# A change to a kernel

A Trainium2 kernel in raw Bass. Each change is traced through the code before it is run; then its result is given, and at the end why.

## The inputs

From the reference program:

~~~python
D_MODEL = 1024
BATCH = 1
SEQ = 128
DEPTH = 2
DEC_BATCH = 1
DEC_SEQ = 128
PAST_LEN = 128
GRID_W = 64
HEAD_DIM = 64
N_MOD = 6
RMS_EPS = 1e-6
N_ATTN_LAYERS = (DEPTH + 1) // 2
N_REC_LAYERS = DEPTH // 2
A_HEADS = D_MODEL // (2 * HEAD_DIM)
A_KV_HEADS = A_HEADS // 4
WINDOW = 128
ROPE_BASE = 10000.0
QBLK = 128
B_HEADS = D_MODEL // (2 * HEAD_DIM)
NA_ROWS = 8
NA_COLS = 16
C_DIM = D_MODEL // 2
C_SHORT = 3
C_EMB = 33
C_FFN = 64
HYENA_MIN_DECAY = math.log(1e-2) / 1.5
HYENA_MAX_DECAY = math.log(1e-2) / 0.3
D_KDIM = 128
D_VDIM = 128
D_HEADS = (D_MODEL // 2) // D_VDIM
D_CHUNK = 32
N_EXPERTS = 64
TOP_K = 8
D_EXPERT = 256
D_SHARED = 256
ROUTE_SCALE = 2.5
MOE_BLK = 128
A_Q = A_HEADS * HEAD_DIM
A_KV = A_KV_HEADS * HEAD_DIM
B_W = B_HEADS * HEAD_DIM
ATTN_SPLITS = (A_Q, A_KV, A_KV, B_W, B_W, B_W)
ATTN_IN = A_Q + 2 * A_KV + 3 * B_W
D_KTOT = D_HEADS * D_KDIM
D_VTOT = D_HEADS * D_VDIM
REC_SPLITS = (3 * C_DIM, D_KTOT, D_KTOT, D_KTOT, D_VTOT, D_VTOT)
~~~

The reference program's inputs, by name, type and shape:

~~~text
x_prompt: float32 [1, 128, 1024]
x_sample: float32 [1, 128, 1024]
cache_a_k: float32 [1, 1, 128, 2, 64]
cache_a_v: float32 [1, 1, 128, 2, 64]
cache_b_k: float32 [1, 1, 128, 8, 64]
cache_b_v: float32 [1, 1, 128, 8, 64]
state_d_fwd: float32 [1, 1, 4, 128, 128]
state_d_bwd: float32 [1, 1, 4, 128, 128]
c: float32 [1, 1024]
c_ctx: float32 [1024]
w_ada: float32 [2, 1024, 6144]
b_ada: float32 [2, 6144]
norm_mix: float32 [2, 1024]
norm_ffn: float32 [2, 1024]
w_in_attn: float32 [1, 1024, 2304]
w_out_attn: float32 [1, 1024, 1024]
sink_a: float32 [1, 8]
rpb_b: float32 [1, 8, 15, 31]
w_in_rec: float32 [1, 1024, 4096]
w_out_rec: float32 [1, 1024, 1024]
conv_w: float32 [1, 3, 1536]
conv_b: float32 [1, 1536]
filt_w1: float32 [1, 33, 64]
filt_b1: float32 [1, 64]
filt_w2: float32 [1, 64, 64]
filt_b2: float32 [1, 64]
filt_w3: float32 [1, 64, 64]
filt_b3: float32 [1, 64]
filt_freq: float32 [1, 64]
filt_w4: float32 [1, 64, 1024]
d_skip: float32 [1, 512]
lb_fwd: float32 [2, 512]
lb_bwd: float32 [2, 512]
norm_d: float32 [1, 128]
w_router: float32 [2, 1024, 64]
router_bias: float32 [2, 64]
w_gate: float32 [2, 64, 1024, 256]
w_up: float32 [2, 64, 1024, 256]
w_down: float32 [2, 64, 256, 1024]
ws_gate: float32 [2, 1024, 256]
ws_up: float32 [2, 1024, 256]
ws_down: float32 [2, 256, 1024]
final_norm: float32 [1024]
~~~

## The kernel

This version passes the check below. Parts that the changes do not touch are left out, as marked.

~~~python
from contextlib import ExitStack
import math
import numpy as np
import concourse.bass as bass
from concourse import mybir
F32 = mybir.dt.float32
BF16 = mybir.dt.bfloat16
I32 = mybir.dt.int32
U8 = mybir.dt.uint8
U32 = mybir.dt.uint32
ALU = mybir.AluOpType
ACT = mybir.ActivationFunctionType
AX = mybir.AxisListType.X
P = 128
D = 1024
KC = D // P
G = 2
NT = 4
ROWS = P // NT
N_MOD = 6
EPS = 1e-6
NE, FE = 64, 256
HD = 64
ATTN_IN, REC_IN = 2304, 4096
QA, KA, VA, QB, KB, VB = 0, 512, 640, 768, 1280, 1792
CQ, CF, CI, CG = 1536, 2048, 3072, 3584
GRID_W, NA_COLS = 64, 16
NHD = 4
LEVELS = [64, 32, 16, 8, 4, 2, 1]
MAGIC = 1.5 * 2.0 ** 23
TWO_PI = 2.0 * math.pi
PI_1, PI_2 = 6.28125, 0.0019350051879882812
PI_3 = TWO_PI - PI_1 - PI_2
BIG = 1e30
CAP = 64
NX = 2
NU_E = NE + NX
NP = NU_E // 2
U = 4
V = U // 2
def constants():
    t = np.arange(P)
    out = {}
    out["ident"] = np.eye(P)
    def exponents(back):
        u, x = t[:, None], t[None, :]
        if back:
            u, x = P - 1 - u, P - 1 - x
        blocks = []
        for m in LEVELS:
            mid = (x // (2 * m)) * 2 * m + m
            blocks.append(np.where((x // m) % 2 == 1, (u >= mid) & (u <= x), (u > x) & (u < mid)))
        blocks.append(u <= x)
        return np.concatenate(blocks, axis=1)
# ... lines 55 to 95 left out
def trunk_kernel(nc, A, out, place):
    stages = []
    ADA = [[("ada", 0), ("ada", 1), ("ada", 2), ("filt", 0), ("ada", 3), ("filt", 1), ("ada", 4), ("filt", 2), ("ada", 5),
# ... lines 99 to 124 left out
    UNITS = [(0, True, hk, 0, 4) for hk in range(2)] + [(0, False, r, 0, 4) for r in range(2)]
    UNITS += [(1, True, hk, b, 2) for hk in range(2) for b in (0, 2)]
    UNITS += [(1, False, r, b, 2) for r in range(2) for b in (0, 2)]
    NU = len(UNITS)
    ATT = []
# ... lines 130 to 133 left out
    AJ = {k: J["att"] + i for i, k in enumerate(ATT)}
    ctx = ExitStack()
    with ctx:
        def sb(name, shape, dt=F32):
            return ctx.enter_context(nc.sbuf_tensor(name, shape, dt))
        def sem(name):
            return ctx.enter_context(nc.semaphore(name))
# ... lines 141 to 144 left out
        xn = sb("xn", [P, G, D])
# ... lines 146 to 150 left out
        wk = big[:, 20480:32768]
# ... lines 152 to 154 left out
        mod = sb("mod", [P, 4, KC, G])
        gain = sb("gain", [P, 4, KC])
        wr = sb("wr", [P, KC, NE])
        rbias = sb("rbias", [P, 2, NE])
        rt = sb("rt", [P, G, 2, NE])
        sel = sb("sel", [P, G, NE])
        s1 = sb("s1", [P, G, NU_E])
        gx = sb("gx", [P, G, NU_E])
        rkg = sb("rkg", [P, G, NU_E, 4], BF16)
        cnt = sb("cnt", [P, NE])
        top = sb("top", [P, 8])
        onehot = sb("onehot", [P, 2, G, 2, CAP], BF16)
        back = sb("back", [P, G * P], BF16)
        sl = sb("sl", [P, 2])
        eint = sb("eint", [P, NX], I32)
        flagi = sb("flagi", [P, 1], I32)
        st = sb("st", [P, 32])
        sink = sb("sink", [P, 8])
        att_st = sb("att_st", [P, NU, 6, 4])
        fsm = sb("fsm", [64, 4])
        nd = sb("nd", [P, P])
        banks = [ctx.enter_context(nc.psum_tensor(f"bank{i}", [P, 512], F32)) for i in range(8)]
        def cs(name, a=0, n=None):
            lo, hi = place[name]
            return cst[:, lo + a:(lo + a + n if n is not None else hi)]
        ident = cs("ident")
        adarow = wk[:, 0:6144]
# ... lines 182 to 190 left out
        PQA, PQB, SQA, SQR, SQB, PKB, SKB, CKB, PKA, SKA, CKA = 0, 4, 8, 12, 16, 20, 24, 28, 32, 33, 34
# ... lines 192 to 205 left out
        E = wk[:, 0:8192].rearrange("p (r h l t) -> p r h l t", r=2, h=NHD, l=8)
        glaT = wk[:, 8192:10240].rearrange("p (a h t) -> p a h t", a=4, h=NHD)
        accS = wk[:, 10240:10752].rearrange("p (h t) -> p h t", h=NHD)
        ob = wk[:, 10752:11264].rearrange("p (h t) -> p h t", h=NHD)
        S0 = wk[:, 11264:12288].rearrange("p (r h v) -> p r h v", r=2, h=NHD)
        QK = hT[:, :, :].rearrange("p (b a h) t -> p b a (h t)", b=2, a=2)
        gu_slot = [big[:, k * 4096:(k + 1) * 4096].rearrange("p (a c f) -> p a c f", a=2, c=KC) for k in range(U)]
        d_slot = [big[:, 16384 + k * 2048:16384 + (k + 1) * 2048].rearrange("p (c n) -> p c n", c=2) for k in range(U)]
        xb = wk[:, 4096:7168].bitcast(BF16).rearrange("p (g a c t) -> p g a c t", g=G, a=3, c=KC)
        hg = wk[:, 7168:7168 + 2 * KC * P].rearrange("p (b c t) -> p b c t", b=2, c=KC)
        sgs = wk[:, 9216:9472]
        hid = wk[:, 9472:9728].rearrange("p (f j) -> p f j", f=2)
        hsT = wk[:, 9728:9984].rearrange("p (f t) -> p f t", f=2)
        ysp = wk[:, 9984:11520].bitcast(BF16).rearrange("p (a n) -> p a n", a=3)
        key = wk[:, 11520:11712]
        pick = wk[:, 11712:12096].rearrange("p (r k e) -> p r k e", r=NX, k=3)
        pe1 = wk[:, 12096:12224].rearrange("p (r e) -> p r e", r=NX)
        split = xn
        prod = xn[:, 1, 0:2 * NX * NE].rearrange("p (r g e) -> p r g e", r=NX, g=G)
        rem = xn[:, 0, :]
        hbd = wk[:, 9984:10496]
        sgd = wk[:, 10496:11008]
        fin = wk[:, 0:2048].rearrange("p (g n) -> p g n", g=G)
        fng = wk[:, 2048:3072]
        mm_done = sem("mm_done")
        ev_done = sem("ev_done")
        cst_in = sem("cst_in")
        x_in = sem("x_in")
        small_in = sem("small_in")
        cvec_in = sem("cvec_in")
        bada_in = sem("bada_in")
        wt_in = [sem(f"wt_in{s}") for s in range(3)]
# ... lines 238 to 250 left out
        mod_ready, row_zero = sem("mod_ready"), sem("row_zero")
        ssq_ready, ms_ready, rt_ready = sem("ssq_ready"), sem("ms_ready"), sem("rt_ready")
        xn_ready, x_ready = sem("xn_ready"), sem("x_ready")
        rot_ready, nab_ready = sem("rot_ready"), sem("nab_ready")
        negm_ready, exp_ready, o_ready = sem("negm_ready"), sem("exp_ready"), sem("o_ready")
        split_ready, tok_ready, mask_ready = sem("split_ready"), sem("tok_ready"), sem("mask_ready")
        sh_gu, sh_sg, sh_h, sh_y = (sem(f"sh_{k}") for k in ("gu", "sg", "h", "y"))
        oh_ready, rk_ready = sem("oh_ready"), sem("rk_ready")
        hga_filled, hga_ev, hgb_filled, hgb_ev = sem("hga_filled"), sem("hga_ev"), sem("hgb_filled"), sem("hgb_ev")
        gu_done, sg_ready, hid_step, h_ready = sem("gu_done"), sem("sg_ready"), sem("hid_step"), sem("h_ready")
        t_done, hsT_ready, sl_ready = sem("t_done"), sem("hsT_ready"), sem("sl_ready")
        y_filled = sem("y_filled")
        y1_ready, r_ready, y2_ready, ysp_ready = sem("y1_ready"), sem("r_ready"), sem("y2_ready"), sem("ysp_ready")
        c_done, acc_read = sem("c_done"), sem("acc_read")
        flag_ready, res_ready, sh_step = sem("flag_ready"), sem("res_ready"), sem("sh_step")
        OV = [{k: sem(f"over{l}_{k}") for k in ("in", "gu", "sg", "step", "h", "y", "add")} for l in range(2)]
        farg_ready = sem("farg_ready")
        hf_ready = sem("hf_ready")
        shf_free, z_ready, y_spec_ready = sem("shf_free"), sem("z_ready"), sem("y_spec_ready")
        hy_done = sem("hy_done")
        lbd_ready, lb_ready, sg3_ready, f_ready, lf_ready, q_ready = (
            sem("lbd_ready"), sem("lb_ready"), sem("sg3_ready"), sem("f_ready"), sem("lf_ready"), sem("q_ready"))
        k_ready, qk_ready, qc_ready, ko_ready = sem("k_ready"), sem("qk_ready"), sem("qc_ready"), sem("ko_ready")
        oss_ready, oms_ready, g_ready = sem("oss_ready"), sem("oms_ready"), sem("g_ready")
        def cols(w, n):
            v = w.rearrange("(p c) n -> p c n", c=KC)
            return [v[:, :, i:min(i + 512, n)] for i in range(0, n, 512)]
# ... lines 278 to 290 left out
        def slot(n):
            return wring[:, n % 3, :].rearrange("p (c n) -> p c n", c=KC)[:, :, 0:order[n].shape[2]]
        def tile_ready(eng, n):
            eng.wait_ge(wt_in[n % 3], 16 * (n // 3 + 1))
        MB = [[banks[(J[f"pos{l}"] + 1 + i) % 8] for i in range(8)] for l in range(2)]
        ACC = [MB[l][3:7] for l in range(2)]
        GUB = [MB[l][0] for l in range(2)]
        TB = [MB[l][1] for l in range(2)]
        YB = [(MB[l][2], MB[l][7]) for l in range(2)]
        def after(eng, s, n):
            if not isinstance(n, int) or n > 0:
                eng.wait_ge(s, n)
        def fill(pe, j):
            if j >= 8:
                pe.wait_ge(ev_done, j - 7)
            return banks[j % 8]
        def take(eng, j):
            eng.wait_ge(mm_done, j + 1)
            if j:
                eng.wait_ge(ev_done, j)
            return banks[j % 8]
        def drained(eng, j):
            eng.wait_ge(ev_done, j + 1)
        def decayed(eng, lev, which, parts):
            m = LEVELS[lev - 1]
            def par(v, k):
                return v.rearrange("p h (b r m) -> p h b r m", r=2, m=m)[:, :, :, k, :]
            dst = QK[:, lev % 2, which, :].rearrange("p (h t) -> p h t", h=NHD)
            for src, r, k in parts:
                ins = eng.tensor_tensor(par(dst, k), par(glaT[:, src], k), par(E[:, r, :, lev - 1, :], k), ALU.mult)
            return ins
        block = ctx.enter_context(nc.Block())
        @block.sync
        def _(sp):
            sp.dma_start(cvec[:, 0, :], A["c_ctx"].rearrange("(p c) -> p c", c=KC)).then_inc(cvec_in, 16)
            sp.dma_start(cvec[:, 1, :], A["c"].rearrange("a (p c) -> (a p) c", c=KC)).then_inc(cvec_in, 16)
            def load_tiles(a, b, early=()):
                for n in range(a, b):
                    if n >= 3 and n - 3 not in early:
                        sp.wait_ge(mm_done, tile_job[n - 3] + 1)
                    sp.dma_start(slot(n), order[n]).then_inc(wt_in[n % 3], 16)
                    if n == 0:
                        sp.dma_start(x[:, 0, :], A["x_prompt"][0]).then_inc(x_in, 16)
                        sp.dma_start(x[:, 1, :], A["x_sample"][0]).then_inc(x_in, 16)
                    if n == 1:
                        sp.dma_start(cst[:, :], A["cst"]).then_inc(cst_in, 16)
            def load_gate_up(k, wg, wu, s):
                for i, w in enumerate((wg, wu)):
                    sp.dma_start(gu_slot[k][:, i], w.rearrange("(p c) f -> p c f", c=KC)).then_inc(s, 16)
            def load_down(k, wd, s):
                sp.dma_start(d_slot[k], wd.rearrange("(p c) n -> p c n", c=2)).then_inc(s, 16)
            def of(w, l, e):
                return A[w][l, bass.ds(e, 1)].rearrange("a k n -> (a k) n") if not isinstance(e, int) else A[w][l, e]
            for l in range(2):
# ... lines 345 to 357 left out
                def load_pair(p, j, ids):
                    sp.wait_ge(gu_done, l * NP + p - 1)
                    for q in range(2):
                        load_gate_up(2 * j + q, of("w_gate", l, ids[q]), of("w_up", l, ids[q]), gu_in[l][2 * j + q])
                    sp.wait_ge(y_filled, 2 * (l * NP + p - 1))
                    for q in range(2):
                        load_down(2 * j + q, of("w_down", l, ids[q]), d_in[l][2 * j + q])
# ... lines 365 to 371 left out
                with sp.If(sp.value_load(flagi[0:1, 0:1], min_val=0, max_val=1) > 0):
                    sp.wait_ge(gu_done, (l + 1) * NP)
                    sp.wait_ge(y_filled, 2 * (l + 1) * NP)
                    with sp.Fori(0, NE) as e:
                        sp.wait_ge(ov["y"], 4 * e)
# ... lines 377 to 379 left out
                if l == 0:
                    sp.wait_ge(gu_done, (l + 1) * NP)
                    load_tiles(tiles["ada", 1], tiles["ada", 1] + 3, early=range(tiles["ada", 1]))
                    sp.wait_ge(x_ready, 2)
        @block.gpsimd
        def _(pool):
            def row(src, n):
                return src.unsqueeze(0).to_broadcast([P, n])
            def bias(l):
                pool.memset(adarow, 0.0).then_inc(row_zero, 1)
                pool.wait_ge(row_zero, l + 1)
                pool.dma_start(adarow[0:G, :], A["b_ada"][l].unsqueeze(0).to_broadcast([G, N_MOD * D])).then_inc(bada_in, 16)
# ... lines 392 to 445 left out
            def keys(g):
                for lev in range(1, 8):
                    if lev in (1, 5):
                        drained(pool, J["E", g, 7 if lev == 1 else 15])
                    if lev >= 3:
                        pool.wait_ge(mm_done, J["S", g, lev - 2] + 1)
                    decayed(pool, lev, 1, ((1, 0, 0), (2, 1, 1))).then_inc(k_ready, 1)
# ... lines 453 to 468 left out
        def _(pe):
            def transposes(stage, src, ready):
                for g in range(G):
                    ready(g)
                    for half in range(2):
                        j = J[stage] + 2 * g + half
                        bk = fill(pe, j)
                        for i in range(4):
                            v = src[:, g, :].rearrange("p (k c) -> p c k", c=KC)[:, 4 * half + i, :]
                            mm = pe.transpose(bk[:, i * P:(i + 1) * P], v, ident)
                        mm.then_inc(mm_done, 1)
            def project(stage, l, name, last_stage):
                drained(pe, last_stage)
                n0 = tiles[name, l]
                for i in range(n_of[name, l]):
                    tile_ready(pe, n0 + i)
                    w = slot(n0 + i)
                    for g in range(G):
                        bk = fill(pe, J[stage] + 2 * i + g)
                        for c in range(KC):
                            mm = pe.matmul(bk[:, 0:w.shape[2]], hT[:, c, g * P:(g + 1) * P], w[:, c, :],
                                           start=(c == 0), stop=(c == KC - 1))
                        mm.then_inc(mm_done, 1)
# ... lines 492 to 536 left out
            def bias_rows():
                pe.wait_ge(att_in, 16 * 20)
                for i in range(2):
                    pe.matmul(fill(pe, J["nab"] + i)[:, :], cs("flip"), nab_in[:, 4 * i:4 * i + 4, :].rearrange("p h k -> p (h k)"),
                              start=True, stop=True).then_inc(mm_done, 1)
            def attention():
                def tr(j, srcs):
                    bk = fill(pe, J["qkT"] + j)
                    for i, s in enumerate(srcs):
                        mm = pe.transpose(bk[:, i * P:(i + 1) * P], s, ident)
                    mm.then_inc(mm_done, 1)
                def b_blocks(src):
                    return [src[:, i * P:(i + 1) * P] for i in range(4)]
# ... lines 550 to 598 left out
            def hyena():
                for g in range(G):
                    pe.wait_ge(z_ready, g + 1)
                    for i in range(2):
                        pe.matmul(fill(pe, J["hyena"] + 2 * g + i)[:, :], cs("dft", i * P, P), proj[:, g, 512:1024],
                                  start=True, stop=True).then_inc(mm_done, 1)
                for g in range(G):
                    pe.wait_ge(y_spec_ready, g + 1)
                    bk = fill(pe, J["hyena"] + 4 + g)
                    for i in range(2):
                        mm = pe.matmul(bk[:, :], cs("dft", (4 + i) * P, P), hyt[:, g, i, :], start=(i == 0), stop=(i == 1))
                    mm.then_inc(mm_done, 1)
# ... lines 611 to 620 left out
                def decays(n):
                    i, r, h = n // 8, n // 4 % 2, n % 4
                    bk = fill(pe, J["E", g, n])
                    lo = CF + r * 512 + h * P
                    pe.matmul(bk[:, :], pr[:, lo:lo + P], cs("expo", r * 1024 + i * 512, 512),
                              start=True, stop=True).then_inc(mm_done, 1)
# ... lines 627 to 667 left out
            def route(l):
                drained(pe, J[f"hTffn{l}"] + 3)
                pe.wait_ge(wr_in, 16 * (l + 1))
                for g in range(G):
                    bk = fill(pe, J[f"route{l}"] + g)
                    for c in range(KC):
                        mm = pe.matmul(bk[:, 0:NE], hT[:, c, g * P:(g + 1) * P], wr[:, c, :], start=(c == 0), stop=(c == KC - 1))
                    mm.then_inc(mm_done, 1)
            def tokens(l):
                for g in range(G):
                    for half in range(2):
                        bk = fill(pe, J[f"tok{l}"] + 2 * g + half)
                        for i in range(4):
                            mm = pe.transpose(bk[:, i * P:(i + 1) * P], hT[:, 4 * half + i, g * P:(g + 1) * P], ident)
                        mm.then_inc(mm_done, 1)
            def positions(l):
                pe.wait_ge(mask_ready, l + 1)
                bk = fill(pe, J[f"pos{l}"])
                before, ones = cs("tail", P, P), cs("ones")
                pe.matmul(bk[:, 0:NE], before, sel[:, 0, :], start=True, stop=True)
                pe.matmul(bk[:, NE:2 * NE], ones, sel[:, 0, :], start=True, stop=False)
                pe.matmul(bk[:, NE:2 * NE], before, sel[:, 1, :], start=False, stop=True)
                pe.matmul(bk[:, 2 * NE:3 * NE], ones, sel[:, 0, :], start=True, stop=False)
                pe.matmul(bk[:, 2 * NE:3 * NE], ones, sel[:, 1, :], start=False, stop=True).then_inc(mm_done, 1)
            def dense_half(w2, bk):
                for f in range(2):
                    for c in range(KC):
                        w = w2[:, c, :].rearrange("p (j f) -> p f j", f=2)[:, f, :]
                        mm = pe.matmul(bk[:, f * 256:(f + 1) * 256], w, hT[:, c, :], start=(c == 0), stop=(c == KC - 1))
                return mm
            def dense_down(wd, outs, done, each):
                for i in range(4):
                    g, half = i // 2, i % 2
                    for f in range(2):
                        mm = pe.matmul(outs[i][:, :], hbd[:, f * 256 + g * P:f * 256 + (g + 1) * P],
                                       wd[:, f, half * 512:(half + 1) * 512], start=(f == 0), stop=(each and f == 1))
                    if each or i == 3:
                        mm.then_inc(done, 1)
            def shared_gate_up(l):
                drained(pe, J[f"route{l}"] + 1)
                pe.wait_ge(gu_in[l][0], 32)
                dense_half(gu_slot[0][:, 0], MB[l][1])
                positions(l)
                dense_half(gu_slot[0][:, 1], MB[l][2]).then_inc(sh_gu, 1)
            def shared_down(l):
                pe.wait_ge(sh_h, l + 1)
                pe.wait_ge(d_in[l][0], 16)
                pe.wait_ge(ev_done, J[f"pos{l}"] + 1)
                dense_down(d_slot[0], ACC[l], sh_y, False)
            def experts(l):
# ... lines 718 to 732 left out
                def gate_up(p, j, it):
                    after(pe, hga_ev, base + p + 1)
                    after(pe, hgb_ev, base + p + 1)
                    for q in range(2):
                        pe.wait_ge(gu_in[l][2 * j + q], 32 * it + 32 * (2 if j == 0 and q == 0 else 1))
                    for c in range(KC):
                        for q in range(2):
                            mm = pe.matmul(gub[CAP * q:CAP * (q + 1), :], hg[:, j, c, CAP * q:CAP * (q + 1)],
                                           gu_slot[2 * j + q][:, :, c, :], start=(c == 0), stop=(c == KC - 1))
                    mm.then_inc(gu_done, 1)
                def turn(p, e, j, last):
                    after(pe, h_ready, base + p + 1)
                    if not last:
                        after(pe, hga_ev, base + p + 2)
                    for f in range(2):
                        pe.transpose(tb[:, f * P:(f + 1) * P], hid[:, f, :], ident)
                    for g in range(G):
                        mm = pe.matmul(tb[:, 256:264], onehot[:, j, g].rearrange("p q s -> p (q s)"),
                                       rkg[:, g, bass.ds(e, 2), :].rearrange("p a n -> p (a n)"), start=(g == 0), stop=(g == 1))
                    mm.then_inc(t_done, 1)
                def down(p, j, it):
                    after(pe, hsT_ready, base + p + 1)
                    for q in range(2):
                        pe.wait_ge(d_in[l][2 * j + q], 16 * it + 16 * (2 if j == 0 and q == 0 else 1))
                    for half in range(2):
                        for f in range(2):
                            for q in range(2):
                                mm = pe.matmul(yb[half][CAP * q:CAP * (q + 1), :], hsT[:, f, CAP * q:CAP * (q + 1)],
                                               d_slot[2 * j + q][:, f, half * 512:(half + 1) * 512], start=(f == 0), stop=(f == 1))
                        mm.then_inc(y_filled, 1)
                def combine(p, last):
                    after(pe, ysp_ready, base + p + 1)
                    for g in range(G):
                        for half in range(2):
                            for a in range(3):
                                mm = pe.matmul(acc[2 * g + half][:, :], back[:, g * P:(g + 1) * P],
                                               ysp[:, a, half * 512:(half + 1) * 512], start=False, stop=(last and a == 2))
                    mm.then_inc(c_done, 1)
                def step(p, j, it, first=False, last=False):
                    gate_up(p, j, it)
                    if not last:
                        gather(p + 1, 1 - j, 0)
                    if not first:
                        combine(p - 1, False)
                    if first:
                        pe.wait_ge(rk_ready, l + 1)
                    turn(p, 2 * p, j, last)
                    if not last:
                        gather(p + 1, 1 - j, 1)
                    down(p, j, it)
# ... lines 783 to 786 left out
                step(1, 1, 0)
                with pe.Fori(1, NP // V - 1) as i:
                    for j in range(V):
                        step(V * i + j, j, i)
# ... lines 791 to 806 left out
            for l in range(2):
                ada(l)
                if l == 0:
                    bias_rows()
                transposes(f"hTmix{l}", xn, lambda g: pe.wait_ge(xn_ready, 4 * l + g + 1))
                project(f"proj{l}", l, "in", J[f"hTmix{l}"] + 3)
                if l == 0:
# ... lines 814 to 821 left out
                project(f"out{l}", l, "out", J[f"oT{l}"] + 3)
                transposes(f"hTffn{l}", xn, lambda g: pe.wait_ge(xn_ready, 4 * l + 2 + g + 1))
                route(l)
                tokens(l)
# ... lines 826 to 829 left out
        def _(act):
            steps = [0]
            def link(ins):
                steps[0] += 1
                ins.then_inc(act_step, 1)
                act.wait_ge(act_step, steps[0])
            def sumsq(n):
# ... lines 837 to 848 left out
            def to_hT(stage, l, which):
                act.wait_ge(mod_ready, 2 * l + which + 1)
                for g in range(G):
                    for half in range(2):
                        j = J[stage] + 2 * g + half
                        bk = take(act, j)
                        for i in range(4):
                            c = 4 * half + i
                            a = act.activation(hT[:, c, g * P:(g + 1) * P], bk[:, i * P:(i + 1) * P], ACT.Identity,
                                               bias=mod[:, 2 * which, c, g:g + 1], scale=mod[:, 2 * which + 1, c, g:g + 1])
                        a.then_inc(ev_done, 1)
            def copy_job(j, dst, n=512):
                bk = take(act, j)
                act.activation(dst, bk[:, 0:n], ACT.Copy).then_inc(ev_done, 1)
            def oT(l):
                for g in range(G):
                    for half in range(2):
                        j = J[f"oT{l}"] + 2 * g + half
                        bk = take(act, j)
                        act.activation(hT[:, 4 * half:4 * half + 4, g * P:(g + 1) * P],
                                       bk[:, :].rearrange("p (c t) -> p c t", c=4), ACT.Copy).then_inc(ev_done, 1)
            def softmaxes():
                for u in range(NU):
# ... lines 872 to 885 left out
            def lower_bounds():
                act.wait_ge(lbd_ready, 1)
                act.activation(lb0, lbt, ACT.Sigmoid).then_inc(lb_ready, 1)
                act.activation(lb1, lbt, ACT.Sigmoid, scale=-1.0).then_inc(lb_ready, 1)
            def gla_gates():
                for g in range(G):
                    pr = proj[:, g, :]
                    act.wait_ge(hy_done, g + 1)
                    act.activation(pr[:, 0:1024], pr[:, CF:CF + 1024], ACT.Sigmoid, scale=-1.0).then_inc(sg3_ready, 1)
                    act.wait_ge(sg3_ready, 4 * g + 1)
                    act.activation(pr[:, CF:CF + 1024], pr[:, CF:CF + 1024], ACT.Sigmoid).then_inc(sg3_ready, 1)
# ... lines 897 to 919 left out
            def route(l):
                for g in range(G):
                    bk = take(act, J[f"route{l}"] + g)
                    if l:
                        act.wait_ge(tok_ready, 4)
                    act.activation(rt[:, g, 0, :], bk[:, 0:NE], ACT.Sigmoid).then_inc(ev_done, 1)
            def tokens(l):
                for n in range(4):
                    act.wait_ge(mm_done, J[f"tok{l}"] + n + 1)
                    bk = banks[(J[f"tok{l}"] + n) % 8]
                    act.activation(xb[:, n // 2, 0, 4 * (n % 2):4 * (n % 2) + 4, :].rearrange("p c t -> p (c t)"), bk[:, :],
                                   ACT.Copy).then_inc(split_ready, 1)
            def dense_sigmoid(s, bk):
                act.activation(sgd, bk[:, :], ACT.Sigmoid).then_inc(s, 1)
            def experts(l):
                base = l * NP
                gub, tb, yb = GUB[l], TB[l], YB[l]
                act.wait_ge(sh_gu, l + 1)
                dense_sigmoid(sh_sg, MB[l][1])
                def half_a(p, b):
                    after(act, hga_filled, base + p + 1)
                    act.activation(hg[:, b, 0:4, :], tb[:, :].rearrange("p (c t) -> p c t", c=4), ACT.Copy).then_inc(hga_ev, 1)
                def sig(p):
                    after(act, gu_done, base + p + 1)
                    act.activation(sgs, gub[:, 0:256], ACT.Sigmoid).then_inc(sg_ready, 1)
                def top_parts(p):
                    after(act, sl_ready, base + p + 1)
                    for half in range(2):
                        after(act, y_filled, 2 * (base + p) + half + 1)
                        act.activation(ysp[:, 0, half * 512:(half + 1) * 512], yb[half][:, :], ACT.Copy,
                                       scale=sl[:, 1:2]).then_inc(y1_ready, 1)
                    for half in range(2):
                        after(act, r_ready, 2 * (base + p) + half + 1)
                        act.activation(ysp[:, 1, half * 512:(half + 1) * 512], rem[:, half * 512:(half + 1) * 512],
                                       ACT.Copy).then_inc(y2_ready, 1)
                def step(p, j, first=False, last=False):
                    if not first:
                        top_parts(p - 1)
                    sig(p)
                    if not last:
                        half_a(p + 1, 1 - j)
                half_a(0, 0)
                step(0, 0, first=True)
                step(1, 1)
                with act.Fori(1, NP // V - 1) as i:
                    for j in range(V):
                        step(V * i + j, j)
                step(NP - 3, 0)
                step(NP - 2, 1)
                step(NP - 1, 0, last=True)
                top_parts(NP - 1)
                act.wait_ge(flag_ready, l + 1)
                ov = OV[l]
                with act.If(act.value_load(flagi[0:1, 0:1], min_val=0, max_val=1) > 0):
                    with act.Fori(0, NE) as e:
                        act.wait_ge(ov["gu"], e + 1)
                        dense_sigmoid(ov["sg"], MB[l][0])
            act.wait_ge(cvec_in, 32)
            act.activation(csg[:, :, :], cvec[:, :, :], ACT.Sigmoid).then_inc(c_sig, 1)
            for l in range(2):
                sumsq(4 * l)
                sumsq(4 * l + 1)
                if l == 0:
# ... lines 983 to 988 left out
                if l == 0:
                    for i in range(10):
                        n = 512 if i < 8 else 256
                        if i < G:
                            bk = take(act, J["proj0"] + i)
                            act.activation(proj[:, i, 0:512].rearrange("p (h k d) -> p k h d", k=2, d=HD),
                                           bk[:, :].rearrange("p (k h d) -> p k h d", k=2, d=HD), ACT.Copy).then_inc(ev_done, 1)
                            continue
                        copy_job(J["proj0"] + i, proj[:, i % 2, (i // 2) * 512:(i // 2) * 512 + n], n)
# ... lines 998 to 1017 left out
        def _(dve):
            steps = [0]
            def link(ins):
                steps[0] += 1
                ins.then_inc(dve_step, 1)
                dve.wait_ge(dve_step, steps[0])
            def norm(n):
# ... lines 1025 to 1030 left out
                if n < 8:
                    dve.tensor_scalar(xn[:, g, :], x[:, g, :], st[:, 4 + g:5 + g], None, ALU.mult).then_inc(xn_ready, 1)
                else:
                    dve.wait_ge(fn_in, 16)
# ... lines 1035 to 1065 left out
            def filter_layer(i):
                j = J["filt", i, 0]
                bk = take(dve, j)
                a, k = fact[:, 0, :], fact[:, 1, :]
                dve.tensor_scalar(a, bk[0:64, 0:P], fsm[:, i:i + 1], fsm[:, 3:4], ALU.add, ALU.mult).then_inc(ev_done, 1)
                drained(dve, j)
                link(dve.tensor_scalar(k, a, 1.0 / TWO_PI, MAGIC, ALU.mult, ALU.add))
                link(dve.tensor_scalar(k, k, MAGIC, None, ALU.subtract))
                for part in (PI_1, PI_2, PI_3):
                    link(dve.scalar_tensor_tensor(out=a, in0=k, scalar=-part, in1=a, op0=ALU.mult, op1=ALU.add))
                dve.tensor_scalar(a, a, 3.1415925, -3.1415925, ALU.min, ALU.max).then_inc(farg_ready, 1)
# ... lines 1077 to 1089 left out
            def bias_rows():
                for i in range(2):
                    bk = take(dve, J["nab"] + i)
                    dve.tensor_tensor(nab[:, 4 * i:4 * i + 4, :], bk[:, :].rearrange("p (h k) -> p h k", h=4),
                                      cs("namask").unsqueeze(1).to_broadcast([P, 4, P]), ALU.add).then_inc(ev_done, 1)
# ... lines 1095 to 1100 left out
                def bc(t, b):
                    return t[:, b, :].unsqueeze(1).to_broadcast([P, 10, 16])
# ... lines 1103 to 1109 left out
            def attention():
                for j in range(9):
                    n = 4 if j < 8 else 3
                    bk = take(dve, J["qkT"] + j)
                    dve.tensor_scalar(qkT[:, 4 * j:4 * j + n, :], bk[:, 0:n * P].rearrange("p (b t) -> p b t", t=P),
                                      HD ** -0.5 if j < 5 else 1.0, None, ALU.mult).then_inc(ev_done, 1)
                def scores(u):
                    g, is_a, half, b0, n = UNITS[u]
                    bk = banks[AJ["s", u] % 8]
                    dve.wait_ge(mm_done, AJ["s", u] + 1)
                    S = bk[:, :].rearrange("p (h k) -> p h k", h=n)
# ... lines 1121 to 1125 left out
                    if is_a:
                        sk = sink[:, 4 * half + b0:4 * half + b0 + n]
                        link(dve.tensor_tensor(s[:, 0, 0:n], s[:, 0, 0:n], sk, ALU.max))
                        link(dve.tensor_tensor(s[:, 3, 0:n], sk, s[:, 0, 0:n], ALU.subtract))
                    dve.tensor_scalar(s[:, 1, 0:n], s[:, 0, 0:n], -1.0, None, ALU.mult).then_inc(negm_ready, 1)
                def denominators(u):
                    g, is_a, half, b0, n = UNITS[u]
                    s = att_st[:, u]
                    drained(dve, AJ["s", u])
                    if is_a:
                        link(dve.tensor_tensor(s[:, 2, 0:n], s[:, 2, 0:n], s[:, 4, 0:n], ALU.add))
                    link(dve.reciprocal(s[:, 5, 0:n], s[:, 2, 0:n]))
                def values(u):
                    g, is_a, half, b0, n = UNITS[u]
                    bk = take(dve, AJ["v", u])
                    dst = xn[:, g, 0:512].rearrange("p (k b d) -> p k b d", k=2, d=HD)[:, half, b0:b0 + n, :] if is_a else \
                        xn[:, g, 512:1024].rearrange("p (b r d) -> p r b d", r=2, d=HD)[:, half, b0:b0 + n, :]
                    dve.tensor_tensor(dst, bk[:, 0:n * HD].rearrange("p (b d) -> p b d", d=HD),
                                      att_st[:, u, 5, 0:n].unsqueeze(2).to_broadcast([P, n, HD]), ALU.mult).then_inc(ev_done, 1)
# ... lines 1145 to 1155 left out
            def add_out(l):
                drained(dve, J["gate", 7, l])
                for i in range(4):
                    bk = take(dve, J[f"out{l}"] + i)
                    g, c = i % 2, slice((i // 2) * 512, (i // 2) * 512 + 512)
                    tmp = wk[:, i * 512:(i + 1) * 512]
                    dve.tensor_tensor(tmp, bk[:, :], gates[:, g, 0, c], ALU.mult).then_inc(ev_done, 1)
                    drained(dve, J[f"out{l}"] + i)
                    link(dve.tensor_tensor(x[:, g, c], x[:, g, c], tmp, ALU.add))
                dve.sem_inc(x_ready, 1)
# ... lines 1166 to 1184 left out
            def positions(l):
                bk = take(dve, J[f"pos{l}"])
                link(dve.scalar_tensor_tensor(out=s1[:, :, 0:NE], in0=bk[:, 0:2 * NE].rearrange("p (g e) -> p g e", g=G), scalar=1.0,
                                              in1=sel[:, :, :], op0=ALU.add, op1=ALU.mult))
                dve.tensor_copy(cnt[:, :], bk[:, 2 * NE:3 * NE]).then_inc(ev_done, 1)
                drained(dve, J[f"pos{l}"])
            def spare_units(l):
# ... lines 1192 to 1196 left out
                link(dve.max(out=top[:, :], in_=key))
                dve.tensor_scalar(flagi[:, :], top[:, NX:NX + 1], 0.0, None, ALU.is_gt).then_inc(flag_ready, 1)
                link(dve.tensor_tensor(pick, k3.unsqueeze(1).to_broadcast([P, NX, 3, NE]),
                                       top[:, 0:NX].unsqueeze(2).unsqueeze(2).to_broadcast([P, NX, 3, NE]), ALU.is_equal))
# ... lines 1201 to 1213 left out
                link(dve.tensor_reduce(st[:, 28:28 + NX], prod[:, :, 0, :], AX, ALU.add))
                dve.tensor_scalar(eint[:, :], st[:, 28:28 + NX], 1.0, None, ALU.subtract).then_inc(res_ready, 1)
            def row_values(l):
                link(dve.tensor_copy(rkg[:, :, :, 0], cs("tok").unsqueeze(2).to_broadcast([P, G, NU_E])))
                left = prod.rearrange("p r g e -> p (r g e)")[:, 0:G * NU_E].rearrange("p (g e) -> p g e", g=G)
                link(dve.tensor_copy(rkg[:, :, :, 1], gx[:, :, :]))
                link(dve.tensor_tensor(left, gx[:, :, :], rkg[:, :, :, 1], ALU.subtract))
                link(dve.tensor_copy(rkg[:, :, :, 2], left))
                dve.tensor_tensor(rkg[:, :, :, 3], left, rkg[:, :, :, 2], ALU.subtract).then_inc(rk_ready, 1)
            def tokens(l):
                for n in range(4):
                    g, cc = n // 2, slice(4 * (n % 2), 4 * (n % 2) + 4)
                    part = [xb[:, g, a, cc, :].rearrange("p c t -> p (c t)") for a in range(3)]
                    rem = split[:, g, (n % 2) * 512:(n % 2) * 512 + 512]
                    dve.wait_ge(split_ready, 4 * l + n + 1)
                    bk = take(dve, J[f"tok{l}"] + n)
                    dve.tensor_tensor(rem, bk[:, :], part[0], ALU.subtract).then_inc(ev_done, 1)
                    drained(dve, J[f"tok{l}"] + n)
                    link(dve.tensor_copy(part[1], rem))
                    dve.tensor_tensor(part[2], rem, part[1], ALU.subtract).then_inc(tok_ready, 1)
                dve.wait_ge(tok_ready, 4 * l + 4)
            def dense_hidden(sg, n_sg, step, n_step, done, b0, b1):
                dve.wait_ge(sg, n_sg)
                dve.tensor_tensor(sgd, sgd, b0[:, :], ALU.mult).then_inc(step, 1)
                dve.wait_ge(step, n_step)
                dve.tensor_tensor(hbd, sgd, b1[:, :], ALU.mult).then_inc(done, 1)
            def experts(l):
                base = l * NP
                gub, tb, yb, acc = GUB[l], TB[l], YB[l], ACC[l]
                def columns(p, e, b):
                    dve.tensor_tensor(onehot[:, b], cs("slot", 0, CAP).unsqueeze(1).unsqueeze(1).to_broadcast([P, G, 2, CAP]),
                                      s1[:, :, bass.ds(e, 2)].unsqueeze(3).to_broadcast([P, G, 2, CAP]), ALU.is_equal).then_inc(oh_ready, 1)
                def half_b(p, b):
                    after(dve, hgb_filled, base + p + 1)
                    dve.tensor_copy(hg[:, b, 4:8, :], gub[:, :].rearrange("p (c t) -> p c t", c=4)).then_inc(hgb_ev, 1)
                def hidden(p):
                    after(dve, sg_ready, base + p + 1)
                    dve.tensor_tensor(sgs, sgs, gub[:, 0:256], ALU.mult).then_inc(hid_step, 1)
                    after(dve, hid_step, base + p + 1)
                    dve.tensor_tensor(hid.rearrange("p f j -> p j f"), sgs.rearrange("p (j f) -> p j f", f=2),
                                      gub[:, 256:512].rearrange("p (j f) -> p j f", f=2), ALU.mult).then_inc(h_ready, 1)
                def turned(p):
                    after(dve, t_done, base + p + 1)
                    dve.tensor_copy(hsT, tb[:, 0:256].rearrange("p (f t) -> p f t", f=2)).then_inc(hsT_ready, 1)
                    dve.tensor_copy(sl[:, 0:1], tb[:, 256:257])
                    for q in range(2):
                        r = slice(CAP * q, CAP * (q + 1))
                        a = 256 + 4 * q
                        ins = dve.tensor_scalar(sl[r, 1:2], tb[r, a + 1:a + 2], tb[r, a + 2:a + 3], tb[r, a + 3:a + 4], ALU.add, ALU.add)
                    ins.then_inc(sl_ready, 1)
                def low_parts(p):
                    for half in range(2):
                        h = slice(half * 512, (half + 1) * 512)
                        after(dve, y1_ready, 2 * (base + p) + half + 1)
                        dve.scalar_tensor_tensor(out=rem[:, h], in0=yb[half][:, :], scalar=sl[:, 1:2], in1=ysp[:, 0, h],
                                                 op0=ALU.mult, op1=ALU.subtract).then_inc(r_ready, 1)
                    dve.tensor_scalar(back[:, :], cs("slot"), sl[:, 0:1], None, ALU.is_equal)
                    for half in range(2):
                        h = slice(half * 512, (half + 1) * 512)
                        after(dve, y2_ready, 2 * (base + p) + half + 1)
                        ins = dve.tensor_tensor(ysp[:, 2, h], rem[:, h], ysp[:, 1, h], ALU.subtract)
                    ins.then_inc(ysp_ready, 1)
                def step(p, j, first=False, ahead=True, last=False):
                    if not first:
                        low_parts(p - 1)
                    hidden(p)
                    turned(p)
                    if ahead:
                        columns(p + 2, 2 * p + 4, j)
                    if not last:
                        half_b(p + 1, 1 - j)
                columns(0, 0, 0)
                columns(1, 2, 1)
                dense_hidden(sh_sg, l + 1, sh_step, l + 1, sh_h, MB[l][1], MB[l][2])
                half_b(0, 0)
                dve.wait_ge(sh_y, l + 1)
                spare_units(l)
                row_values(l)
                step(0, 0, first=True)
                step(1, 1)
                with dve.Fori(1, NP // V - 1) as i:
                    for j in range(V):
                        step(V * i + j, j)
                step(NP - 3, 0)
                step(NP - 2, 1, ahead=False)
                step(NP - 1, 0, ahead=False, last=True)
                low_parts(NP - 1)
                dve.wait_ge(c_done, (l + 1) * NP)
                for g in range(G):
                    for half in range(2):
                        h = slice(half * 512, (half + 1) * 512)
                        tmp = xn[:, g, h]
                        ins = dve.tensor_tensor(tmp, acc[2 * g + half][:, :], gates[:, g, 1, h], ALU.mult)
                        if g == G - 1 and half:
                            ins.then_inc(acc_read, 1)
                            dve.wait_ge(acc_read, l + 1)
                        else:
                            link(ins)
                        link(dve.tensor_tensor(x[:, g, h], x[:, g, h], tmp, ALU.add))
                overflow(l)
                dve.sem_inc(x_ready, 1)
            def overflow(l):
                ov = OV[l]
                dve.wait_ge(flag_ready, l + 1)
                with dve.If(dve.value_load(flagi[0:1, 0:1], min_val=0, max_val=1) > 0):
                    rest = xn[:, 0, 0:G * NE].rearrange("p (g e) -> p g e", g=G)
                    part = xn[:, 0, 128:128 + G * NE].rearrange("p (g e) -> p g e", g=G)
                    dve.scalar_tensor_tensor(out=rest, in0=s1[:, :, 0:NE], scalar=float(CAP), in1=gx[:, :, 0:NE],
# ... lines 1322 to 1351 left out
            def hyena():
# ... lines 1353 to 1355 left out
                dve.wait_ge(gla_in, 64)
                dve.tensor_tensor(lbt, lb1, lb0, ALU.subtract).then_inc(lbd_ready, 1)
                dve.wait_ge(conv_in, 64)
                n = 0
# ... lines 1360 to 1389 left out
                for g in range(G):
                    j = J["hyena"] + 4 + g
                    y = take(dve, j)
                    dve.tensor_tensor(xn[:, g, 0:512], y[:, :], proj[:, g, 0:512], ALU.mult).then_inc(ev_done, 1)
                    drained(dve, j)
                    dve.sem_inc(hy_done, 1)
            def gla_gates():
                for g in range(G):
                    pr = proj[:, g, :]
                    dve.wait_ge(sg3_ready, 4 * g + 4)
                    f = pr[:, CF:CF + 1024]
                    link(dve.tensor_tensor(pr[:, 0:1024], pr[:, 0:1024], lb1, ALU.mult))
                    link(dve.tensor_tensor(f, f, lb1, ALU.mult))
                    dve.tensor_tensor(f, f, lb0, ALU.add).then_inc(f_ready, 1)
                    q = pr[:, CQ:CQ + 512]
                    dve.tensor_tensor(q, q, sgq[:, g, :], ALU.mult).then_inc(q_ready, 1)
                    gg = pr[:, CG:CG + 512]
                    link(dve.tensor_tensor(gg, gg, pr[:, 1024:1536], ALU.mult))
            def gla(g):
# ... lines 1409 to 1412 left out
                def build(lev):
                    if lev in (1, 5):
                        drained(dve, J["E", g, 7 if lev == 1 else 15])
                    if lev >= 3:
                        dve.wait_ge(mm_done, J["S", g, lev - 2] + 1)
                    decayed(dve, lev, 0, ((0, 0, 1), (0, 1, 0))).then_inc(qk_ready, 1)
                def empty(lev):
                    bk = take(dve, J["S", g, lev])
                    b4 = bk[:, :].rearrange("p (h t) -> p h t", h=NHD)
                    if lev == 0:
                        dve.tensor_tensor(accS, b4, ident.unsqueeze(1).to_broadcast([P, NHD, P]), ALU.mult).then_inc(ev_done, 1)
                    else:
                        mask = lmask[:, (lev - 1) * P:lev * P].unsqueeze(1).to_broadcast([P, NHD, P])
                        dve.copy_predicated(accS, mask, b4).then_inc(ev_done, 1)
# ... lines 1427 to 1431 left out
                if g == 1:
                    dve.wait_ge(mm_done, J["S", 1, 7] + 1)
                    for r in range(2):
                        ins = dve.tensor_tensor(QK[:, 0, r, :].rearrange("p (h t) -> p h t", h=NHD), glaT[:, 0],
                                                E[:, r, :, 7, :], ALU.mult)
                        link(ins) if r == 0 else ins.then_inc(qc_ready, 1)
                bk = take(dve, J[f"glaO{g}"])
                dve.tensor_copy(ob, bk[:, :].rearrange("p (h t) -> p h t", h=NHD)).then_inc(ev_done, 1)
# ... lines 1440 to 1485 left out
_INS = ['x_prompt', 'x_sample', 'cache_a_k', 'cache_a_v', 'cache_b_k', 'cache_b_v', 'state_d_fwd', 'state_d_bwd', 'c',
# ... lines 1487 to 1490 left out
_OUTS = [("y_prompt", (1, 128, 1024)), ("y_sample", (1, 128, 1024)), ("new_a_k", (1, 1, 128, 2, 64)),
         ("new_a_v", (1, 1, 128, 2, 64)), ("new_b_k", (1, 1, 128, 8, 64)), ("new_b_v", (1, 1, 128, 8, 64)),
         ("new_d_fwd", (1, 1, 4, 128, 128)), ("new_d_bwd", (1, 1, 4, 128, 128))]
def kernel(**inputs):
# ... lines 1495 to 1501 left out
    for name in _INS + ["cst", "lmask"]:
        a = cst if name == "cst" else lmask if name == "lmask" else _np.ascontiguousarray(inputs[name])
        arrays[f"in_{name}_dram"] = a
        args[name] = nc.dram_tensor(f"in_{name}_dram", a.shape, _mybir.dt.from_np(a.dtype), kind="ExternalInput").ap()
    outs = {}
    for name, shape in _OUTS:
        outs[name] = nc.dram_tensor(f"out_{name}_dram", shape, _mybir.dt.float32, kind="ExternalOutput").ap()
# ... lines 1509 to 1512 left out
~~~

## The check

Each version is built for the chip and then run in the instruction-level simulator with its race detector on. The run must end, and the outputs must be finite and agree with the reference within bounds. A version can fail by a data race, a semaphore race, a deadlock, NaN or inf, wrong values, a read of memory that it has not written, or a refusal by the build. The simulator fills memory that was never written with NaN and refuses most reads of bytes that still belong to an earlier tile. The race detector takes semaphore waits and drains, with what follows from them, as order. Queue order serves between TensorE's matmuls and transposes, except in the row-tile case below; on another engine it does not order a compute instruction's write after an earlier compute instruction's read, whatever the distance. It also counts as data races, when nothing orders them, two engines on one PSUM bank and 32-partition quadrant, reads included; two matmuls from different row tiles of one tiling mode into one bank and quadrant; and two Pool instructions in which different Q7 cores both read or both write the same 16 partitions, the cores being counted from each operand's start partition. A wait on an engine's compute instruction covers its earlier compute instructions. Most reads of SBUF or PSUM bytes last written under another tensor's name are refused, padding included.

## Change 1, to the kernel above

~~~diff
--- before.py
+++ after.py
@@ -164,7 +164,7 @@
         cnt = sb("cnt", [P, NE])
         top = sb("top", [P, 8])
         onehot = sb("onehot", [P, 2, G, 2, CAP], BF16)
-        back = sb("back", [P, G * P], BF16)
+        back = sb("back", [P, G * P])
         sl = sb("sl", [P, 2])
         eint = sb("eint", [P, NX], I32)
         flagi = sb("flagi", [P, 1], I32)
@@ -216,13 +216,12 @@
         sgs = wk[:, 9216:9472]
         hid = wk[:, 9472:9728].rearrange("p (f j) -> p f j", f=2)
         hsT = wk[:, 9728:9984].rearrange("p (f t) -> p f t", f=2)
-        ysp = wk[:, 9984:11520].bitcast(BF16).rearrange("p (a n) -> p a n", a=3)
+        yg = wk[:, 9984:11008]
         key = wk[:, 11520:11712]
         pick = wk[:, 11712:12096].rearrange("p (r k e) -> p r k e", r=NX, k=3)
         pe1 = wk[:, 12096:12224].rearrange("p (r e) -> p r e", r=NX)
         split = xn
         prod = xn[:, 1, 0:2 * NX * NE].rearrange("p (r g e) -> p r g e", r=NX, g=G)
-        rem = xn[:, 0, :]
         hbd = wk[:, 9984:10496]
         sgd = wk[:, 10496:11008]
         fin = wk[:, 0:2048].rearrange("p (g n) -> p g n", g=G)
@@ -260,7 +259,7 @@
         gu_done, sg_ready, hid_step, h_ready = sem("gu_done"), sem("sg_ready"), sem("hid_step"), sem("h_ready")
         t_done, hsT_ready, sl_ready = sem("t_done"), sem("hsT_ready"), sem("sl_ready")
         y_filled = sem("y_filled")
-        y1_ready, r_ready, y2_ready, ysp_ready = sem("y1_ready"), sem("r_ready"), sem("y2_ready"), sem("ysp_ready")
+        yga_ready, ygb_ready = sem("yga_ready"), sem("ygb_ready")
         c_done, acc_read = sem("c_done"), sem("acc_read")
         flag_ready, res_ready, sh_step = sem("flag_ready"), sem("res_ready"), sem("sh_step")
         OV = [{k: sem(f"over{l}_{k}") for k in ("in", "gu", "sg", "step", "h", "y", "add")} for l in range(2)]
@@ -761,12 +760,12 @@
                                                d_slot[2 * j + q][:, f, half * 512:(half + 1) * 512], start=(f == 0), stop=(f == 1))
                         mm.then_inc(y_filled, 1)
                 def combine(p, last):
-                    after(pe, ysp_ready, base + p + 1)
+                    after(pe, yga_ready, base + p + 1)
+                    after(pe, ygb_ready, base + p + 1)
                     for g in range(G):
                         for half in range(2):
-                            for a in range(3):
-                                mm = pe.matmul(acc[2 * g + half][:, :], back[:, g * P:(g + 1) * P],
-                                               ysp[:, a, half * 512:(half + 1) * 512], start=False, stop=(last and a == 2))
+                            mm = pe.matmul(acc[2 * g + half][:, :], back[:, g * P:(g + 1) * P],
+                                           yg[:, half * 512:(half + 1) * 512], start=False, stop=last)
                     mm.then_inc(c_done, 1)
                 def step(p, j, it, first=False, last=False):
                     gate_up(p, j, it)
@@ -942,19 +941,13 @@
                 def sig(p):
                     after(act, gu_done, base + p + 1)
                     act.activation(sgs, gub[:, 0:256], ACT.Sigmoid).then_inc(sg_ready, 1)
-                def top_parts(p):
+                def rows_a(p):
                     after(act, sl_ready, base + p + 1)
-                    for half in range(2):
-                        after(act, y_filled, 2 * (base + p) + half + 1)
-                        act.activation(ysp[:, 0, half * 512:(half + 1) * 512], yb[half][:, :], ACT.Copy,
-                                       scale=sl[:, 1:2]).then_inc(y1_ready, 1)
-                    for half in range(2):
-                        after(act, r_ready, 2 * (base + p) + half + 1)
-                        act.activation(ysp[:, 1, half * 512:(half + 1) * 512], rem[:, half * 512:(half + 1) * 512],
-                                       ACT.Copy).then_inc(y2_ready, 1)
+                    after(act, y_filled, 2 * (base + p) + 1)
+                    act.activation(yg[:, 0:512], yb[0][:, :], ACT.Copy, scale=sl[:, 1:2]).then_inc(yga_ready, 1)
                 def step(p, j, first=False, last=False):
                     if not first:
-                        top_parts(p - 1)
+                        rows_a(p - 1)
                     sig(p)
                     if not last:
                         half_a(p + 1, 1 - j)
@@ -967,7 +960,7 @@
                 step(NP - 3, 0)
                 step(NP - 2, 1)
                 step(NP - 1, 0, last=True)
-                top_parts(NP - 1)
+                rows_a(NP - 1)
                 act.wait_ge(flag_ready, l + 1)
                 ov = OV[l]
                 with act.If(act.value_load(flagi[0:1, 0:1], min_val=0, max_val=1) > 0):
@@ -1261,21 +1254,15 @@
                         a = 256 + 4 * q
                         ins = dve.tensor_scalar(sl[r, 1:2], tb[r, a + 1:a + 2], tb[r, a + 2:a + 3], tb[r, a + 3:a + 4], ALU.add, ALU.add)
                     ins.then_inc(sl_ready, 1)
-                def low_parts(p):
-                    for half in range(2):
-                        h = slice(half * 512, (half + 1) * 512)
-                        after(dve, y1_ready, 2 * (base + p) + half + 1)
-                        dve.scalar_tensor_tensor(out=rem[:, h], in0=yb[half][:, :], scalar=sl[:, 1:2], in1=ysp[:, 0, h],
-                                                 op0=ALU.mult, op1=ALU.subtract).then_inc(r_ready, 1)
+                def rows_b(p):
+                    after(dve, sl_ready, base + p + 1)
+                    after(dve, y_filled, 2 * (base + p) + 1)
                     dve.tensor_scalar(back[:, :], cs("slot"), sl[:, 0:1], None, ALU.is_equal)
-                    for half in range(2):
-                        h = slice(half * 512, (half + 1) * 512)
-                        after(dve, y2_ready, 2 * (base + p) + half + 1)
-                        ins = dve.tensor_tensor(ysp[:, 2, h], rem[:, h], ysp[:, 1, h], ALU.subtract)
-                    ins.then_inc(ysp_ready, 1)
+                    after(dve, y_filled, 2 * (base + p) + 2)
+                    dve.tensor_scalar(yg[:, 512:1024], yb[1][:, :], sl[:, 1:2], None, ALU.mult).then_inc(ygb_ready, 1)
                 def step(p, j, first=False, ahead=True, last=False):
                     if not first:
-                        low_parts(p - 1)
+                        rows_b(p - 1)
                     hidden(p)
                     turned(p)
                     if ahead:
@@ -1297,7 +1284,7 @@
                 step(NP - 3, 0)
                 step(NP - 2, 1, ahead=False)
                 step(NP - 1, 0, ahead=False, last=True)
-                low_parts(NP - 1)
+                rows_b(NP - 1)
                 dve.wait_ge(c_done, (l + 1) * NP)
                 for g in range(G):
                     for half in range(2):
~~~

### Trace

1. The diff, hunk by hunk.
 - `back` goes from BF16 to F32, [128, 256], so 512 to 1024 bytes per partition.
 - `ysp` (BF16, three parts, `wk[9984:11520]`) becomes `yg`, F32, `wk[9984:11008]`. The view `rem = xn[:, 0, :]` goes.
 - Semaphores `y1_ready, r_ready, y2_ready, ysp_ready` become `yga_ready, ygb_ready`.
 - `combine` on TensorE waits for both new semaphores and issues one fp32 matmul per (g, half) instead of three bf16 ones. `stop=last`.
 - ScalarE: `top_parts` becomes `rows_a`, which writes `yg[:, 0:512]` from `yb[0]`.
 - VectorE: `low_parts` becomes `rows_b`, which writes `back` and `yg[:, 512:1024]` from `yb[1]`.
 - The step calls and the tail calls are renamed. Neighbouring parts of `gather`, `experts`, `overflow` and `spare_units` are left out.

2. Trip counts. NU_E = 66, NP = 33, V = 2. The loops run `step(0)`, `step(1)`, then `Fori(1, 15)` with i = 1..14, so p = 2..29, then 30, 31, 32. `rows_a(p-1)` and `rows_b(p-1)` run for p-1 = 0..31, and the tail call gives 32: 33 increments per layer on each new semaphore. `combine(p)` waits for `base + p + 1`: 1 for p = 0, 17 for p = 16, 33 for p = 32. Layer 1 has base 33 and ends at 66. One instruction increments each semaphore per trip, so no different increment can meet a wait.

3. Who writes `yg` and `back` before the first read? `act.activation(yg[:, 0:512], ...)` covers columns 0 to 511 on all 128 partitions, and `dve.tensor_scalar(yg[:, 512:1024], ...)` the rest. `combine` reads half 0 and half 1 after both waits. `back` is written just before the second, on VectorE; a wait on `ygb_ready` covers an engine's earlier instructions under the check. `yb[half]` is written on partitions 0-63 and 64-127 for q = 0 and 1, so its rows are complete. The reads are closed.

4. Can `back` be overwritten while `combine(p-1)` still reads it? The removed `y1_ready` wait used to stand in front of that write. Now `after(dve, y_filled, 2 * (base + p) + 1)` stands there. TensorE in step p issues `combine(p-1, False)`, then `turn`, then `down(p, j, it)`, whose half 0 makes that increment. The Trainium skill's TensorE page says matmuls start and complete in program order. For p = 1 the wait is for 3, and values 1 and 2 came from `down(0)`; only `down(1)` half 0, after `combine(0)`, gives 3. `rows_a` has the same wait before `yg[:, 0:512]`, and `rows_b` waits for the next value before `yg[:, 512:1024]`. Both writes follow the old reads.

5. Is `sl` safe? Its writers are in `turned(p)` on VectorE, and `rows_b(p)` reads it after `sl_ready >= base + p + 1`, the increment of the last of those writes. The earlier q = 0 write and `sl[:, 0:1]` are covered too. The other direction matters more: ScalarE reads `sl[:, 1:2]` in `rows_a(p)`, and the removed `y1_ready` wait had ordered VectorE behind that read. The chain now is `turned(p+1)` waits for `t_done >= base + p + 2`; that comes from `turn(p+1)`, which TensorE issues after `combine(p)`, which waited for `yga_ready >= base + p + 1`. The read is finished before the overwrite.

6. PSUM banks. `YB` is MB[2] and MB[7]. Half 0 of `down(p)` fills MB[2] and increments to 2(base+p)+1; ScalarE then reads MB[2] while TensorE fills MB[7]: different banks. VectorE touches MB[7] only after 2(base+p)+2. VectorE no longer reads MB[2] in this chain at all, so the two readers never share a bank. `down(p+1)` rewrites both banks after `combine(p)`, which waited for both readers. In unit 0, MB[2] was last read by VectorE in `dense_hidden`; that is before `turned(0)` and its `sl_ready`, which `rows_a(0)` awaits.

7. What else hung on the removed waits?
 - `sgs`: `sig(p+1)` on ScalarE overwrites what `hidden(p)` reads. `rows_a(p)` precedes it and keeps `after(act, sl_ready, base + p + 1)`, incremented after `hidden(p)`.
 - `tb`: a later gather writes it after `gate_up(p)`, whose wait `hgb_ev >= base + p + 1` is met by `half_b(p)`, issued after `turned(p-1)`. The waits inside `gather` are left out, but this order already suffices.
 - `hid`, `hsT`, `onehot`: their overwrites follow `t_done`, untouched.
 - `xn[:, 0]`: the intermediate `rem` traffic vanishes, and the final `tmp` write still follows `c_done`.

8. Overlap with the dense views. `hbd` is `wk[9984:10496]` and `sgd` is `wk[10496:11008]`; `yg` covers exactly those. Could `rows_a(0)` overwrite `hbd` under the shared down projection? VectorE does `dve.wait_ge(sh_y, l + 1)` before `step(0, 0, first=True)`, so `sl_ready` for unit 0 follows that matmul's completion. `sgd` was last read on VectorE to make `hbd`, and `sh_h`, `sh_y` order it. At layer 1, VectorE's new `hbd` follows `c_done >= 33`, and ScalarE's new `sgd` waits for `sh_gu` from TensorE, later than `combine(32)`. In the overflow branch ScalarE waits for `ov["gu"]`, a TensorE increment; the producing lines are left out. All these views belong to `big`, so no other tensor's name is involved.

9. Deadlock? In step p TensorE needs `rows_a(p-1)` and `rows_b(p-1)`. They need `y_filled` up to 2(base+p), from `down(p-1)` in the previous TensorE step, and `sl_ready` from `turned(p-1)`. Before `rows_b(p-1)` VectorE only has `half_b(p)`, whose fill is issued in TensorE step p-1 ahead of `down`. ScalarE likewise passes `half_a(p)` from step p-1. No wait points forward. The last trip, `rows_a(32)` and `rows_b(32)`, needs 2·33 = 66, reached by `down(32)`.

10. Legality and values. Both matmul operands are now fp32; fp32 matmuls already appear with 512 columns, for instance with `cs("dft", ...)`, and 512 fp32 fill one bank. Writes to `back` and `yg` are fp32 in SBUF. Each instruction has at most one PSUM tensor input; the pointer scalars are fp32. The sum `back.T @ yg` is a one-hot gather of y times the gate, replacing three bf16 pieces that added up to the same number. `acc` stays open through `start=False`, seeded by `shared_down`. The last call's flag lies in left-out lines, but `stop=last` keeps the prior meaning, and the skill's PSUM page says the last flag has no effect. Growth in space is 512 bytes; the total cannot be formed.

11. Weighing. No fault emerged. The riskiest new access is the `back` overwrite without `y1_ready`, closed by `after(dve, y_filled, 2 * (base + p) + 1)`; next is the `sl` overwrite, closed through `t_done` behind `combine`. What remains open is only a left-out line that still used a removed name, which nothing printed suggests. The forecast is that the version passes.

Verdict before the run: it passes the check (chance of passing: 90 in 100).

### Result

The version passed the check. It also gave the right result on a Trainium2 chip.

## Why change 1 passed

A near version failed with a data race:

~~~text
RaceCondition: Single-core race (core 0)
READ(sl) without proper synchronization with prior op WRITE(sl) which is DVE instruction #248, but this READ is only synchronized with DVE instructions through #246.
Prior Instruction I-5105 : DVE TensorCopy out=[dt.float32@sl_set:[[2, 128], [1, 1]]] in=[dt.float32@bank5_set+256:[[512, 128], [1, 1]]] 
[cut]
~~~

From that version to this one:

~~~diff
--- before.py
+++ after.py
@@ -1256,4 +1256,6 @@
                     ins.then_inc(sl_ready, 1)
                 def rows_b(p):
+                    after(dve, sl_ready, base + p + 1)
+                    after(dve, y_filled, 2 * (base + p) + 1)
                     dve.tensor_scalar(back[:, :], cs("slot"), sl[:, 0:1], None, ALU.is_equal)
                     after(dve, y_filled, 2 * (base + p) + 2)
~~~

The easiest place to break is the first line of work in `rows_b`: the `tensor_scalar` that writes `back` takes `sl[:, 0:1]` as its scalar. `turned` wrote that column earlier on the same engine with `dve.tensor_copy(sl[:, 0:1], tb[:, 256:257])`. The Trainium skill's VectorE page states the rule: the drain between Vector instructions does not make a same-engine read-after-write safe, and a semaphore does.

The near version lacks `after(dve, sl_ready, base + p + 1)`. Its message names a READ of `sl` ordered only through DVE #246, against WRITE #248, the `TensorCopy` into `sl`. The reading instruction is cut; it is likely that `back` write. With the wait, `ins.then_inc(sl_ready, 1)` on the last `sl` write covers the copy as well.

In the kernel before the change, `low_parts` first waited for `y1_ready`, which ScalarE raised only after its own `sl_ready` wait; that removed wait supplied the order.

The second added line, `after(dve, y_filled, 2 * (base + p) + 1)`, does not remove the reported fault: of VectorE's increments `down(p)` waits only for `hsT_ready`, which is raised before the copy into `sl`. It does order the overwrite of `back` after `combine(p - 1)`, but `turned(p)` has already waited for `t_done` from `turn(p)`, which TensorE issues after that combine. A version lacking only this line was not run.

The trace in hindsight. The forecast was right. Step 5 decided it, by placing the read in `rows_b(p)` after `sl_ready`; step 4 closed the overwrite of `back` by a wait that suffices, though the `t_done` wait in `turned(p)` already ordered it. Step 5 treats the overwrite of `sl` only against ScalarE's read; VectorE's own reads are protected by the same chain through `ygb_ready`, which it does not say. Step 9 is false in "VectorE only has `half_b(p)`": the preceding trip also issues `columns(p + 1, ...)` there, which carries no wait, so its conclusion stands. Step 8's overflow order, step 10's last `stop` flag and the use of removed names rested on left-out lines; the pass gives no sign of a fault there.

To carry over. When a change removes a cross-engine handshake, check whether it also ordered a Vector instruction behind an earlier Vector write of its per-partition scalar, and find the wait that now does so. Do the same for the buffer that instruction overwrites while TensorE may still be reading it.
